# A change to a kernel

A Trainium2 kernel in raw Bass. Each change is traced through the code before it is run; then its result is given, and at the end why.

## The inputs

From the reference program:

~~~python
D_MODEL = 1024
BATCH = 1
SEQ = 128
DEPTH = 2
DEC_BATCH = 1
DEC_SEQ = 512
PAST_LEN = 128
GRID_W = 64
D_SSM = 1024
HEAD_DIM_SSM = 64
N_HEADS_SSM = D_SSM // HEAD_DIM_SSM
N_GROUPS_SSM = 4
D_STATE = 128
D_CONV = 5
SSD_CHUNK = 128
CONV_DIM = D_SSM + 2 * N_GROUPS_SSM * D_STATE
D_GMLP = 1024
N_GROUPS_GMLP = 8
GMLP_GROUP_DIM = D_GMLP // N_GROUPS_GMLP
GMLP_CHUNK = 128
IN_SIZES = (CONV_DIM, D_SSM, 2 * N_HEADS_SSM, D_GMLP, D_GMLP, D_GMLP, D_MODEL, D_MODEL)
D_IN = CONV_DIM + D_SSM + 2 * N_HEADS_SSM + 3 * D_GMLP + 2 * D_MODEL
EPS = 1e-6
kernel_name = 'hybrid_ssd_gmlp_diffusion_step'
_drawn_inputs = setup_inputs
def setup_inputs(seed: int = 0) -> dict:
    key = jax.random.key(seed)
    ks = jax.random.split(key, 24)
    nrm = jax.random.normal
    f32 = jnp.float32
    dt_lo = CONV_DIM + D_SSM
    dt_hi = dt_lo + 2 * N_HEADS_SSM
    w_in = nrm(ks[5], (DEPTH, D_MODEL, D_IN), f32) * D_MODEL ** -0.5
    w_in = w_in.at[:, :, dt_lo:dt_hi].multiply(0.1)
    dt_init = jnp.exp(jax.random.uniform(ks[8], (DEPTH, 2, N_HEADS_SSM), f32,
                                         np.log(1e-3), np.log(1e-1)))
    dt_bias = dt_init + jnp.log(-jnp.expm1(-dt_init))
    return {
        'x_prompt': nrm(ks[0], (BATCH, SEQ, D_MODEL), f32),
        'x_sample': nrm(ks[1], (DEC_BATCH, DEC_SEQ, D_MODEL), f32),
        'state_ssm': 0.5 * nrm(ks[2], (DEC_BATCH, DEPTH, 2, N_HEADS_SSM, HEAD_DIM_SSM, D_STATE), f32),
        'c': nrm(ks[3], (DEC_BATCH, D_MODEL), f32),
        'c_ctx': nrm(ks[4], (D_MODEL,), f32),
        'w_ada': nrm(ks[6], (DEPTH, D_MODEL, 3 * D_MODEL), f32) * 0.5 * D_MODEL ** -0.5,
        'b_ada': 0.01 * nrm(ks[7], (DEPTH, 3 * D_MODEL), f32),
        'norm_w': 1.0 + 0.1 * nrm(ks[9], (DEPTH, D_MODEL), f32),
        'w_in': w_in,
        'conv_w': nrm(ks[10], (DEPTH, D_CONV, CONV_DIM), f32) * D_CONV ** -0.5,
        'conv_b': 0.01 * nrm(ks[11], (DEPTH, CONV_DIM), f32),
        'dt_bias': dt_bias,
        'a_log': jnp.log(jax.random.uniform(ks[12], (DEPTH, 2, N_HEADS_SSM), f32, 1.0, 16.0)),
        'd_skip': 1.0 + 0.1 * nrm(ks[13], (DEPTH, N_HEADS_SSM), f32),
        'ssm_norm_w': 1.0 + 0.1 * nrm(ks[14], (DEPTH, D_SSM), f32),
        'w_out_m': nrm(ks[15], (DEPTH, D_SSM, D_MODEL), f32) * D_SSM ** -0.5,
        'sgu_ln_w': 1.0 + 0.1 * nrm(ks[16], (DEPTH, D_GMLP), f32),
        'sgu_ln_b': 0.1 * nrm(ks[17], (DEPTH, D_GMLP), f32),
        'w_sp': nrm(ks[18], (DEPTH, N_GROUPS_GMLP, GMLP_CHUNK, GMLP_CHUNK), f32) * GMLP_CHUNK ** -0.5,
        'b_sp': 1.0 + 0.1 * nrm(ks[19], (DEPTH, N_GROUPS_GMLP, GMLP_CHUNK), f32),
        'w_out_g': nrm(ks[20], (DEPTH, D_GMLP, D_MODEL), f32) * D_GMLP ** -0.5,
        'w_out': nrm(ks[21], (DEPTH, D_MODEL, D_MODEL), f32) * D_MODEL ** -0.5,
        'final_norm_w': 1.0 + 0.1 * nrm(ks[22], (D_MODEL,), f32),
    }
def setup_inputs(seed=0):
    import zlib
    import numpy as np
    out = dict(_drawn_inputs(seed))
    spreads = {}
    factors = {'conv_b': 2.886,
     'd_skip': 12.576,
     'sgu_ln_w': 5.518,
     'sgu_ln_b': 4.897,
     'b_sp': 5.325,
     'ssm_norm_w': 2.768}
    for name, (base, spread) in spreads.items():
        noise = np.random.default_rng([zlib.crc32(name.encode()), seed]).standard_normal(out[name].shape)
        drawn = base * np.exp(spread * noise) if base else spread * noise
        out[name] = __import__('jax').numpy.asarray(drawn.astype(out[name].dtype))
    for name, factor in factors.items():
        out[name] = (out[name] * factor).astype(out[name].dtype)
    return out
~~~

## The kernel

This version passes the check below. Parts that the changes do not touch are left out, as marked.

~~~python
from contextlib import ExitStack
import concourse.bass as bass
from concourse import mybir
P = 128
DEPTH, DM = 2, 1024
KC = DM // P
CTX, LAT = 128, 512
TOK = CTX + LAT
HALF = TOK // 2
GW, GH = 64, LAT // 64
NCH = TOK // P
NH, HD, NG = 16, 64, 4
# ... lines 13 to 15 left out
PAD = TAPS // 2
CW = CTX + PAD + LAT
LAT0 = CTX + PAD
RAW = CW + 2 * PAD
PITCH = (RAW + 7) // 8 * 8
# ... lines 21 to 26 left out
V_AT = (3, 4, 9, 10, 15, 16, 22, 23)
# ... lines 28 to 34 left out
KS = [k + KC // 2 * half for k in range(KC // 2) for half in (0, 1)]
def accumulator_uses():
    uses, count, at = {}, [0, 0], 0
    def take(key):
        uses[key] = at, count[at]
        count[at] += 1
    for L in range(DEPTH):
        for p in range(NT):
            t = L * NT + p
            if p in V_AT[1::2]:
                uses[t] = uses[t - 1]
                continue
            take(t)
            at = 1 - at
            if p == 0:
                take(("dt", L))
                if L > 0:
                    at = 1 - at
    return uses
ACC_USES = accumulator_uses()
def weight_at(p):
    if p in CONV_AT:
        return 1 + CONV_AT.index(p)
    if p in V_AT:
        return 17 + V_AT.index(p)
    if p >= T_OUT or p < T_G:
        return 1 + p
    if p >= T_M:
        return 51 + 4 * GLM_AT.index(p) if p in GLM_AT else 52 + 4 * OM_AT.index(p)
    if p >= T_ZM:
        return 41 + p - T_ZM
    return 49 + 4 * ((p - T_G) // 2) + (p - T_G) % 2
F32 = mybir.dt.float32
F32R = mybir.dt.float32r
ALU = mybir.AluOpType
ACT = mybir.ActivationFunctionType
AXX = mybir.AxisListType.X
A_UNITS = [(c, g) for g in range(NG) for c in range(NCH)]
B_UNITS = [(c, g) for c in range(NCH) for g in range(NG)]
NU = len(A_UNITS)
# ... lines 75 to 81 stand in the diff
B_AT = [divmod(8 * T_G + 6 * b, 8) for b in range(NU + 2)]
B_AT = [(T_G - 2, 4), (T_G - 1, 8)] + [(p, k + 1) for p, k in B_AT[2:]]
STANDS = sorted([(at, "a", n) for n, at in enumerate(A_AT)]
                + [(PBB_AT, "pbb", 0)]
                + [(at, "sp", n) for n, at in enumerate(SP_AT)] + [(at, "b", n) for n, at in enumerate(B_AT)])
def stands(p):
    return [(at[1], what, n) for at, what, n in STANDS if at[0] == p]
JOBS_FIRST = [(0, q, h) for h in (0, 1) for q in (1, 0)]
NF = len(JOBS_FIRST)
JOBS_LATER = [(0, 2, 0), (0, 2, 1)] + [(1, q, h) for q in (1, 0, 2) for h in (0, 1)]
ADA_AT = [[T_ZM + 3, T_ZM + 5, T_ZM + 7] + [T_M + n for n in range(17)] + [T_OUT + n + 1 for n in range(4)],
          [T_M + n + 1 for n in range(8)]]
ADA_BASE = (0, 24)
JOB_AT = [{T_M + 2: 1, T_M + 6: 2, T_M + 10: 3, T_M + 14: 4, T_OUT + 1: 5, T_OUT + 5: 6}, {T_M + 6: 7, T_M + 10: 8}]
SUMS_AT = {T_OUT: 5, T_OUT + 4: 6}
def ada_step(L, p):
    return ADA_BASE[L] + ADA_AT[L].index(p + 1) if p + 1 in ADA_AT[L] else None
def order_act():
    out = [(8 * (T_UZ + n + 1), "uz", n) for n in range(16)] + [(8 * (T_G + 2 * j + 1), "glg", j) for j in range(8)]
    out += [(8 * p + k + 0.5, what, n) for (p, k), what, n in STANDS if p > T_UZ and what in ("a", "b")]
    out += [(8 * 27 + 4, "root", 0)] + [(8 * p + k + 5, "yghi", j) for j, (p, k) in enumerate(SP_AT)]
    return [(what, n) for at, what, n in sorted(out)]
def order_dve():
    out = [(8 * (T_UZ + n + 1) + 1, "uz", n) for n in range(1, 16, 2)]
    out += [(8 * (T_G + 2 * j + 2) + 1, "og", j) for j in range(8)]
    out += [(8 * p + k, "a", n) for n, (p, k) in enumerate(A_AT) if 9 <= n < NU]
    out += [(8 * 25 + 3 + 3 * c, "bn", c) for c in range(NCH)] + [(8 * 26 + 7.5, "var", 0), (8 * 27 + 5, "rv", 0),
                                                                             (8 * 27 + 1.5, "pbb", 0)]
    out += [(8 * 27 + 6 + 3 * c, "ln", c) for c in range(NCH)] + [(8 * (30 + i) + 1.5, "scan", i) for i in range(6)]
    for j, (p, k) in enumerate(SP_AT):
        out += [(8 * p + k + 4, "sp", j), (8 * p + k + 7, "yglo", j)]
    out += [(8 * p + k, "b", n) for n, (p, k) in enumerate(B_AT)]
    return [(what, n) for at, what, n in sorted(out)]
class Chain:
    def __init__(self, eng, sem):
        self.eng, self.sem, self.n = eng, sem, 0
    def mark(self, ins):
        ins.then_inc(self.sem, 1)
        self.n += 1
        return self.n
    def wait(self, n=None):
        self.eng.wait_ge(self.sem, self.n if n is None else n)
    def link(self, ins):
        self.mark(ins)
        self.wait()
def build(nc, xT, wts, wada, cT, bada, normw, finalw, ssmw, convw, dtb, alog, dskip, lnw, lnb,
# ... lines 128 to 133 stand in the diff
    def region(nbytes):
        at = pos[0]
        pos[0] += (nbytes + 31) // 32 * 32
        assert pos[0] <= nc.sbuf_usable_end, pos[0]
        return at
    def place(name, shape, at, dt=F32):
        return nc.alloc_sbuf_tensor_at(name, shape, dt, offset=at)
    def new(name, shape, dt=F32):
        n = 4
        for s in shape[1:]:
            n *= s
        return place(name, shape, region(n), dt)
    ACTB = KC * TOK * 4
    h_hi = new("h_hi", [P, KC, TOK], F32R)
    r_hl = region(ACTB)
    h_lo = place("h_lo", [P, KC, TOK], r_hl, F32R)
    h_pre = place("h_pre", [P, KC, TOK], r_hl)
    w_st = new("w_st", [P, 2, KC * P])
    w_hi = new("w_hi", [P, 2, KC * P], F32R)
    w_lo = new("w_lo", [P, 2, KC * P], F32R)
    r_v = region(ACTB)
    v_tok = place("v_tok", [P, KC, NCH, P], r_v)
    yg_hi = place("yg_hi", [P, KC, TOK], r_v, F32R)
    mg = place("mg", [P, KC, TOK], r_v)
    xf = place("xf", [P, KC, TOK], r_v)
    mh_lo = place("mh_lo", [P, KC, TOK], r_v, F32R)
    r_uz = region(KC * (TOK + 2) * 4)
    p_lo = place("p_lo", [P, KC, TOK + 2], r_uz, F32R)
    uz = place("uz", [P, KC, TOK], r_uz)
    yg_lo = place("yg_lo", [P, KC, TOK], r_uz, F32R)
    mga = place("mga", [P, KC, TOK], r_uz)
    r_r = region(ACTB)
    mh_hi = place("mh_hi", [P, KC, TOK], r_r, F32R)
    r_x = region(ACTB)
    x_tok = place("x_tok", [P, NCH, DM], r_x)
    xr = place("xr", [P, KC, TOK], r_x)
    r_bc = region(8 * CW * 4)
# ... lines 171 to 178 left out
    xo = place("xo", [P, 2, PITCH], r_t + 20 * PITCH)
# ... lines 180 to 196 left out
    xs = [place(f"xs{i}", [P, NCH, 4, 32], r_c + i * TOK * 4) for i in range(2)]
# ... lines 198 to 246 left out
    def sem(name):
        return ctx.enter_context(nc.semaphore(name))
    w_landed = [sem("w_landed0"), sem("w_landed1")]
    w_split, tile_done, w_go = sem("w_split"), sem("tile_done"), sem("w_go")
    acc_free = [sem("acc_free0"), sem("acc_free1")]
    consts_in, consts_made, x_in = sem("consts_in"), sem("consts_made"), sem("x_in")
    norm_in, x_half = sem("norm_in"), sem("x_half")
    x_stored, out_done, wsp_in = sem("x_stored"), sem("out_done"), sem("wsp_in")
    st_in, st_stored = sem("st_in"), sem("st_stored")
    ada_in = [sem("ada_in0"), sem("ada_in1")]
    ada_used, ada_mm = sem("ada_used"), sem("ada_mm")
    pre_in = [sem(f"pre_in{i}") for i in range(2 * NF)]
    row_mm, row_out, job_read = sem("row_mm"), sem("row_out"), sem("job_read")
    c_in, ct_ready, sc_ready = sem("c_in"), sem("ct_ready"), sem("sc_ready")
    sq_ready, sq_used, ssq_ready, stat_ready = sem("sq_ready"), sem("sq_used"), sem("ssq_ready"), sem("stat_ready")
    root_ready, rstd_ready, rbc_ready = sem("root_ready"), sem("rstd_ready"), sem("rbc_ready")
    hpre_ready, hhi_ready, h_ready = sem("hpre_ready"), sem("hhi_ready"), sem("h_ready")
    dte_arg, dte_ready = sem("dte_arg"), sem("dte_ready")
    dtu_ready, dtl_ready = sem("dtu_ready"), sem("dtl_ready")
    ea_ready, diag_ready, ea_mm = sem("ea_ready"), sem("diag_ready"), sem("ea_mm")
    tmT_ready, tm_ready, cum_mm = sem("tmT_ready"), sem("tm_ready"), sem("cum_mm")
    cum_stored, cum_in = sem("cum_stored"), [sem("cum_in0"), sem("cum_in1")]
    cumT_mm, cum_ready, ex_arg, ex_ready = sem("cumT_mm"), sem("cum_ready"), sem("ex_arg"), sem("ex_ready")
    pads_ready, cv_ready, cvt_ready, conv_done = sem("pads_ready"), sem("cv_ready"), sem("cvt_ready"), sem("conv_done")
    xs_in, xt_done, ln_ready = [sem("xs_in0"), sem("xs_in1")], sem("xt_done"), sem("ln_ready")
    bt_mm, bt_ready, xw_ready, s_mm, s_out = sem("bt_mm"), sem("bt_ready"), sem("xw_ready"), sem("s_mm"), sem("s_out")
    scan_done, vvar, vroot = sem("scan_done"), sem("vvar"), sem("vroot")
    fbg_ready, t_ready, d_ready, e_ready = sem("fbg_ready"), sem("t_ready"), sem("d_ready"), sem("e_ready")
    gm_ready, gb_ready = sem("gm_ready"), sem("gb_ready")
    m_ready, y_out = sem("m_ready"), sem("y_out")
    zt_ready = sem("zt_ready")
    pbb_mm, pbb_ready, sp_mm, sp_used = sem("pbb_mm"), sem("pbb_ready"), sem("sp_mm"), sem("sp_used")
    ya_ready, yghi_ready, yg_ready = sem("ya_ready"), sem("yghi_ready"), sem("yg_ready")
    y2_ready, ymhi_ready, ym_ready = sem("y2_ready"), sem("ymhi_ready"), sem("ym_ready")
    ry_ready, gt_ready, mg_ready, mhi_ready, mh_ready = sem("ry_ready"), sem("gt_ready"), sem("mg_ready"), sem("mhi_ready"), sem("mh_ready")
    amul_ready, rs_ready = sem("amul_ready"), sem("rs_ready")
    phi_ready, plo_ready, sh_ready = sem("phi_ready"), sem("plo_ready"), sem("sh_ready")
    part_ready, part_out, sum_ready = sem("part_ready"), sem("part_out"), sem("sum_ready")
    dtrow_ready, raw_ready = sem("dtrow_ready"), sem("raw_ready")
    sel_ready, v_made, sums_made = sem("sel_ready"), sem("v_made"), sem("sums_made")
# ... lines 287 to 292 stand in the diff
    s_act, s_dve, s_pool = sem("s_act"), sem("s_dve"), sem("s_pool")
    def ada_first(n):
        return ada_pre[:, n, :, :] if n < 4 * NF - 1 else ada_st[:, 0, :, :]
    def job_rows(n):
        return acc[n][:, 0, :] if n < 2 else X[2][:, :]
    def acc_of(t):
        return acc[ACC_USES[t][0]]
    def f(ap):
        return ap.bitcast(F32)
    def chunk_off(c):
        return 0 if c == 0 else LAT0 + P * (c - 1)
    def xcols(pair, c):
        return pair[1][:, 0:P] if c == 0 else pair[0][:, P * (c - 1):P * c]
    def sq_base(n):
        return 7 * n - max(n - 1, 0) // 2
    def evacuated(eng, t):
        eng.wait_ge(acc_free[ACC_USES[t][0]], ACC_USES[t][1] + 1)
    def raw_buf(p):
        return c_buf[2 if p in ("dt", 2) else 3]
    def halves(buf):
        return buf[:, 0:TOK].rearrange("p (b n) -> p b n", b=2)
    def store_y(eng, n):
        part, (k0, k1) = [(part, ks) for part in range(len(LAST)) for ks in LAST_KS[part]][n]
        rows = slice(P * LAST[part][0], P * LAST[part][1])
        eng.dma_start(yT[:, k0:k1, rows], xr[:, k0:k1, rows]).then_inc(out_done, 16)
    block = ctx.enter_context(nc.Block())
    @block.sync
    def _(sp):
        def weight(t, slot):
            L, p = divmod(t, NT)
            at = L * (N_TILES) + weight_at(p)
            dst, src = w_st[:, slot, :], wts[at, :, :]
            if p in V_AT:
                n, half = KC * P // 2, V_AT.index(p) % 2
                dst = dst.rearrange("p (t n) -> p t n", t=2)
                src = wts[at - half:at - half + 2, :, n * half:n * (half + 1)].rearrange("t p n -> p t n")
            sp.dma_start(dst, src).then_inc(w_landed[slot], 16)
        def ada(n):
            if n >= 2:
                sp.wait_ge(ada_used, n - 1)
            L, q, hf = JOBS_LATER[n // 4]
            sp.dma_start(ada_st[:, n % 2, :, :], wada[L, q, hf, n % 4, :, :, :]).then_inc(ada_in[n % 2], 16)
        def dt_weight(L):
            sp.dma_start(dtw[:, :, :], wts[L * (N_TILES), :, :].rearrange("p (k n) -> p k n", n=P)[:, :, 0:32])\
                .then_inc(dtw_in, 16)
        def x_gather(L, j):
            if j >= 2:
# ... lines 340 to 350 stand in the diff
                dst = dst[0:32] if dst is dtb_sb else dst[:]
                sp.dma_start(dst, src).then_inc(consts_in, 16)
        sp.dma_start(c_sb[:, :, :], cT).then_inc(c_in, 16)
        sp.dma_start(xr[:, 0:KC // 2, :], xT[:, 0:KC // 2, :]).then_inc(x_half, 16)
        sp.dma_start(xr[:, KC // 2:KC, :], xT[:, KC // 2:KC, :]).then_inc(x_in, 16)
        sp.dma_start(bada_sb[:, :, :], bada).then_inc(norm_in, 16)
        sp.dma_start(normw_sb[:, :, :], normw).then_inc(norm_in, 16)
        sp.dma_start(ea[:, :], alog).then_inc(norm_in, 16)
        for n in range(4 * NF):
            L, q, hf = JOBS_FIRST[n // 4]
            sp.dma_start(ada_first(n), wada[L, q, hf, n % 4, :, :, :]).then_inc(pre_in[n // 2], 16)
            if n == 7:
                dt_weight(0)
                weight(0, 0)
        weight(1, 1)
        load_consts()
        for t in range(2, DEPTH * NT):
            L, p = divmod(t, NT)
            sp.wait_ge(w_split, WQ * (t - 1))
            weight(t, t % 2)
            if p in XG_AT:
                x_gather(L, XG_AT[p])
            j = (p - T_G - 5) // 2
            if 0 <= j < KC and p == T_G + 2 * j + 5:
                evacuated(sp, L * NT + T_G + 2 * j + 1)
                sp.dma_start(mga_dram[:, j, :], c_buf[(1, 4)[j % 2]][:, :]).then_inc(mga_out[j % 2], 16)
            if p == T_ZM + 1:
                sp.wait_ge(tile_done, L * NT + T_ZM)
                for half in xf_stored:
                    sp.wait_ge(half, 32 * KC // 2 * (L + 1))
                for i, k in enumerate((slice(0, KC // 2), slice(KC // 2, KC))):
                    sp.dma_start(xf[:, k, :], xf_dram[:, k, :]).then_inc(xf_in[i], 16)
            if p == T_ZM + 5:
                sp.wait_ge(tile_done, L * NT + T_ZM)
                for half in mga_out:
                    sp.wait_ge(half, 16 * KC // 2 * (L + 1))
                sp.dma_start(mga[:, :, :], mga_dram).then_inc(mga_in, 16)
            if L < DEPTH - 1 and p == T_OUT + 3:
                evacuated(sp, L * NT + OM_AT[KC - 1])
                dt_weight(L + 1)
            for i in range(len(ADA_AT[L])):
                if p == (ADA_AT[L][i - 2] + 3 if i >= 2 else T_ZM + 3):
                    if i == 0:
                        sp.wait_ge(y_out, NU * (L + 1))
                    ada(ADA_BASE[L] + i)
        for n in (0, 1, 2, 3, 4, 6, 8):
            sp.wait_ge(fin_ready, n + 1)
            store_y(sp, n)
        sp.wait_ge(out_done, 16 * sum(len(ks) for ks in LAST_KS))
        sp.wait_ge(st_stored, 32 * NG * DEPTH)
        sp.wait_ge(x_stored, 16)
# ... lines 402 to 446 left out
    def _(pe):
# ... lines 448 to 452 left out
        def v_tile(t, half, ready=None, hooks=()):
            j = V_AT.index(t % NT) // 2
            if half == 0:
# ... lines 456 to 461 left out
            for i in range(KC // 2):
                k = KC // 2 * half + i
# ... lines 464 to 502 left out
        def dt_part(L, half):
            a = acc_of(("dt", L))
            if half == 0:
                acc_ready(("dt", L))
            pe.wait_ge(dts_ready, 2 * L + half + 1)
            for hf, at, n, v in ((0, 0, CTX, 0), (0, CTX, HALF - CTX, 1), (1, 0, HALF, 1)):
                for j in range(DTG):
                    k = DTG * half + j
                    mm(a[32 * j:32 * j + 32, hf, at:at + n], dts[:, k, v, :], xr[:, k, hf * HALF + at:hf * HALF + at + n],
                       start=(half == 0 and at == 0), stop=(half == 1 and hf == 0 and at > 0))
# ... lines 513 to 740 left out
        for L in range(DEPTH):
            T0 = L * NT
            h = (h_hi, h_lo)
            def stand(what, n):
                return lambda: {"a": lambda: a_burst(L, n),
                                "pbb": lambda: pbb_products(L),
                                "sp": lambda: spatial(L, n), "b": lambda: b_burst(L, n)}[what]()
            def within(p):
                return [(k, stand(what, n)) for k, what, n in stands(p)]
            if L == 0:
                opening(*h)
            else:
# ... lines 753 to 755 left out
                for half in range(2):
                    dt_part(L, half)
# ... lines 758 to 797 left out
    def _(act):
# ... lines 799 to 802 left out
        def pieces(a, dst_ctx, dst_lat, L):
            n0 = (HALF - CTX) // GW
# ... lines 805 to 808 left out
            return [(dst_ctx, a[:, 0, 0:CTX]),
                    (lat[:, 0:n0, :], a[:, 0, CTX:HALF].rearrange("p (r w) -> p r w", w=GW)),
# ... lines 811 to 821 left out
        def rs_copy(n):
            act.wait_ge(rbc_ready, n + 1)
            A(c_buf[4][:, CTX:TOK], X[0][:, :], ACT.Copy)
            A(c_buf[4][:, 0:CTX], X[1][:, 0:P], ACT.Copy).then_inc(rs_ready, 1)
        def warm_root():
            own.link(A(warm[:, :], eps_sb[:, :], ACT.Sqrt))
        def square(n, k, src):
# ... lines 829 to 832 left out
            A(c_buf[2 + k % 2][:, :], src, ACT.Square).then_inc(sq_ready, 1)
# ... lines 834 to 851 left out
        for L in range(DEPTH):
            T0 = L * NT
            def h_high(k):
                act.wait_ge(hpre_ready, 8 * L + k + 1)
                for v, cols in ((0, slice(0, CTX)), (1, slice(CTX, TOK))):
# ... lines 857 to 864 left out
            def raw_row(i):
                r = raw[:, i % 2, :]
                return r[:, PAD:PAD + CTX], r[:, PAD + LAT0:PAD + LAT0 + LAT]
            dt_row = c_buf[0][:, 0:CTX], c_buf[0][:, CTX:TOK]
# ... lines 869 to 886 left out
            else:
# ... lines 888 to 891 left out
                def raw_conv(p):
                    evacuated(act, T0 + p)
                    for n, (dst, src) in enumerate(pieces(halves(raw_buf(p)), *raw_row(p), L)):
                        last = A(dst, src, ACT.Identity, bias=bsh[:, p, min(n, 1):min(n, 1) + 1])
                    last.then_inc(raw_ready, 1)
                raw_conv(0)
                evacuated(act, ("dt", L))
                for n, (dst, src) in enumerate(pieces(halves(raw_buf("dt")), *dt_row, L)):
                    last = A(dst, src, ACT.Identity, bias=bsh[:, RAWT, min(n, 1):min(n, 1) + 1])
                last.then_inc(dtrow_ready, 1)
                for k in range(1, KC):
                    h_high(k)
            def a_copies(a):
                if a > 0:
                    c, g = A_UNITS[a - 1]
                    n = NU * L + a
                    act.wait_ge(s_mm, n)
                    cols = slice(g * GC, (g + 1) * GC)
                    if c == 0:
                        if g > 0 or L > 0:
                            act.wait_ge(st_stored, 32 * (NG * L + g))
                        A(ctx_st[:, :], X[3][:, :], ACT.Copy).then_inc(s_out, 1)
                        act.wait_ge(s_out, n)
                        for d in range(2):
                            act.dma_start(st_out[L, d, :, cols], ctx_st[:, d * GC:(d + 1) * GC])\
                                .then_inc(st_stored, 16)
                    else:
                        if c < NCH - 1:
                            last = A(states[2 * c][:, cols], X[3][:, 0:GC], ACT.Copy)
                        if c > 1:
                            last = A(states[2 * (c - 2) + 1][:, cols], X[3][:, GC:2 * GC], ACT.Copy)
                        last.then_inc(s_out, 1)
                if a < NU:
                    n = NU * L + a
                    act.wait_ge(bt_mm, n + 1)
                    if a >= 2:
                        act.wait_ge(s_mm, n - 1)
# ... lines 929 to 936 stand in the diff
                if n > 0:
                    act.wait_ge(conv_done, n)
                if CONV_AT[i] in XS_AT:
                    x_store(XS_AT[CONV_AT[i]])
                A(cvt[:, 0:CW], cv[:, i % 2, 0:CW], ACT.Tanh).then_inc(cvt_ready, 1)
            def copies(p):
                for k, what, n in stands(p):
                    if what == "a":
                        a_copies(n)
            for p in range(T_UZ):
                t = T0 + p
                if L == 0 or p >= RAWT:
                    act.wait_ge(tile_done, t + 1)
                if p in V_AT:
                    j, half = divmod(V_AT.index(p), 2)
                    if half == 1:
                        g = slice(2 * j, 2 * j + 2)
                        free(t, A(v_tok[:, g, 0:NCH - 1, :].rearrange("p g c n -> p c g n"),
                                  acc_of(t)[:, :, :].rearrange("p b (c g n) -> p (b c) g n", c=2, n=P),
                                  ACT.Gelu_apprx_tanh))
                        A(v_tok[:, g, NCH - 1, :], X[V_BANK[j]][:, 2 * P:4 * P].rearrange("p (g n) -> p g n", n=P),
                          ACT.Gelu_apprx_tanh).then_inc(v_made, 1)
                    if L > 0 and p == RAWT + 1:
                        conv_tanh(NRAW - 1)
                    if p in XS_AT:
                        x_store(XS_AT[p])
                    copies(p + 1)
                    continue
                i = CONV_AT.index(p)
                if L > 0 and i < NRAW:
                    if i > 0:
                        raw_conv(p)
                        conv_tanh(i - 1)
                        (dt_exp, dt_log)[i - 1]()
                        copies(p + 1)
                    continue
                if i >= 2:
                    act.wait_ge(cv_ready, NCONV * L + i - 1)
                else:
                    act.wait_ge(pads_ready, L + 1)
                for dst, src in pieces(acc_of(t), *raw_row(i), L):
                    last = A(dst, src, ACT.Copy)
                free(t, last)
                if i == (4, 5)[L]:
                    act.wait_ge(cum_ready, L + 1)
                    for d in range(2):
                        act.dma_start(cum_dram[L, NH * d:NH * (d + 1), :], cum_t[32 * d:32 * d + NH, :])\
                            .then_inc(cum_stored, 16)
                    act.wait_ge(ex_arg, L + 1)
                    A(ex[:, :, :, :], ex[:, :, :, :], ACT.Exp).then_inc(ex_ready, 1)
                    for rows in (slice(0, NH), slice(64, 64 + NH)):
                        A(c_buf[4][rows, :], cum_t[rows, :], ACT.Exp).then_inc(exr_ready, 1)
                    act.wait_ge(exr_ready, 2 * (L + 1))
                    for d in range(2):
                        act.dma_start(ex_dram[L, :, d, :, :], c_buf[4][64 * d:64 * d + NH, :]).then_inc(ex_stored, 16)
                if i == 9:
                    act.dma_start(lnb_sb[:, :], lnb[L:L + 1, :].rearrange("l (k p) -> p (l k)", p=P),
                                  allow_slow_non_contiguous=True).then_inc(wsp_in, 16)
                    act.dma_start(states[0][:, :], h0[L, 0, :, :]).then_inc(st_in, 16)
                    act.dma_start(states[2 * (NCH - 2) + 1][:, :], h0[L, 1, :, :]).then_inc(st_in, 16)
                if L == 0 and i == 1:
                    dt_exp()
# ... lines 999 to 1004 stand in the diff
            def load_cum(b):
                c, g = B_UNITS[b]
                for d in range(2):
                    h = NH * d + HPG * g
                    act.dma_start(cum_bc[b % 2][:, d, :, :],
                                  cum_dram[L, h:h + HPG, P * c:P * (c + 1)].partition_broadcast(P))\
                        .then_inc(cum_in[b % 2], 16)
            def load_ex(u):
                c, g = B_UNITS[u]
                rows = ex_dram[L, g, :, :, P * c:P * (c + 1)].rearrange("d (i e) t -> e (d i) t", e=2)
                for e in range(2):
                    act.dma_start(ex_bc[u % 2][HD * e:HD * (e + 1), :, :].rearrange("p d (i t) -> p (d i) t", t=P),
                                  rows[e].partition_broadcast(HD)).then_inc(ex_in[u % 2], 16)
            for what, n in order_act():
                if what == "a":
                    a_copies(n)
                elif what == "root":
                    act.wait_ge(vvar, L + 1)
                    A(rv[:, :, :], mv[:, :, 1:2], ACT.Sqrt, bias=eps_sb[:, 0:1]).then_inc(vroot, 1)
                elif what == "yghi":
                    act.wait_ge(ya_ready, 8 * L + n + 1)
                    A(yg_hi[:, n, :], c_buf[4][:, :], ACT.Copy).then_inc(yghi_ready, 1)
                elif what == "uz":
                    t = T0 + T_UZ + n
                    act.wait_ge(tile_done, t + 1)
                    if n % 2 == 0:
                        free(t, A(halves(uz[:, n // 2, :]), acc_of(t)[:, :, 0:HALF], ACT.Gelu_apprx_tanh))
                    else:
                        if n > 1:
                            evacuated(act, t - 2)
                        else:
                            act.wait_ge(xt_done, 8 * (L + 1))
                        A(halves(c_buf[0]), acc_of(t)[:, :, 0:HALF], ACT.Tanh, scale=0.5).then_inc(zt_ready, 1)
                    if n == 12:
                        act.wait_ge(cum_stored, 32 * (L + 1))
                        act.wait_ge(ex_stored, 32 * (L + 1))
                        act.wait_ge(scan_done, L + 1)
                        load_cum(0)
                        load_cum(1)
                elif what == "glg":
# ... lines 1045 to 1089 left out
            for j in range(8):
# ... lines 1091 to 1102 left out
                if j == 1:
                    act.wait_ge(rbc_ready, 2 * L + 2)
                    A(c_buf[2][:, CTX:TOK], X[0][:, :], ACT.Copy, scale=0.5)
                    A(c_buf[2][:, 0:CTX], X[1][:, 0:P], ACT.Copy, scale=0.5).then_inc(ry_ready, 1)
# ... lines 1107 to 1109 left out
            for j in range(8):
# ... lines 1111 to 1135 left out
                if L < DEPTH - 1:
                    act.wait_ge(amul_ready, L + 3)
                    for v, cols in ((0, slice(0, CTX)), (1, slice(CTX, TOK))):
# ... lines 1139 to 1147 left out
    def _(dve):
# ... lines 1149 to 1154 left out
        def ada(n):
            job, part = n // 4, n % 4
            src = ada_st[:, n % 2, :, :]
# ... lines 1158 to 1162 left out
            for kk in range(2):
                k = 2 * part + kk
                for v in range(2):
                    o, w, s = ada_acc[job % 2][:, v, :], src[:, kk, :], sc[:, 1, k, v:v + 1]
# ... lines 1167 to 1198 left out
        def add_square(n, k):
            dve.wait_ge(sq_ready, 8 * n + k + 1)
            src = c_buf[2 + k % 2][:, :]
            ins = nc.vector.tensor_copy(ssq[:, :], src) if k == 0 else TT(ssq[:, :], ssq[:, :], src, ALU.add)
# ... lines 1203 to 1230 left out
        for L in range(DEPTH):
            T0 = L * NT
            for at in (0, PAD + CTX, RAW - PAD):
                last = nc.vector.memset(raw[:, :, at:at + PAD], 0.0)
            last.then_inc(pads_ready, 1)
            SEG = ((0, slice(0, CTX), X[1][:, 0:CTX]), (1, slice(CTX, TOK), X[0][:, 0:LAT]))
# ... lines 1237 to 1263 left out
            if L == 0:
                dve.wait_ge(rbc_ready, 1)
                for half in range(2):
                    k0 = KC // 2 * half
                    if half == 1:
# ... lines 1269 to 1277 left out
                    job_out(2 * half + 1)
# ... lines 1279 to 1323 left out
                own.link(TT(e, e, u, ALU.mult))
                own.link(TT(lu, lu, e, ALU.subtract))
                own.link(STT(out=tm[:, :, 0:32], in0=dtv, scalar=0.0, in1=lu, op0=ALU.max, op1=ALU.add))
                STT(out=tm[:, :, 32:64], in0=tm[:, :, 0:32], scalar=-1.0,
                    in1=ea_bc[:, L, :].unsqueeze(1).broadcast_to([P, NCH, 32]), op0=ALU.mult, op1=ALU.mult)\
                    .then_inc(tm_ready, 1)
            def decay_args():
                dve.wait_ge(cum_mm, L + 1)
                cf = X[3][:, 0:80].rearrange("p (c h) -> p c h", h=NH)
                eb = X[3][:, 80:160].rearrange("p (c h) -> p c h", h=NH)
                tot = X[3][:, 160:320].rearrange("p (c d h) -> p d c h", d=2, h=NH)
                TS(ncf[:, :, :], cf, -1.0, None, ALU.mult)
                nc.vector.tensor_copy(ebs[:, :, :], eb)
                nc.vector.tensor_copy(ex[:, 1, :, :], eb)
                nc.vector.tensor_copy(ex[:, 2, :, :], tot[:, 0])
                own.link(nc.vector.tensor_copy(ex[:, 3, :, :], tot[:, 1]))
                TT(ex[:, 0, :, :], ex[:, 2, :, :], ncf[:, :, :], ALU.add).then_inc(ex_arg, 1)
            def cum_rows():
                for at, sign in ((0, 1.0), (32, -1.0), (64, 1.0)):
                    rows = slice(at, at + NH)
                    TS(cum_t[rows, P:TOK], X[2][rows, :], sign, None, ALU.mult)
                    last = TS(cum_t[rows, 0:P], X[3][rows, 320:320 + P], sign, None, ALU.mult)
                last.then_inc(cum_ready, 1)
            def state_weights():
                dve.wait_ge(ex_ready, L + 1)
                for d in range(2):
                    last = TT(ex[:, d, :, :], ex[:, d, :, :], tm[:, :, NH * d:NH * (d + 1)], ALU.mult)
                own.link(last)
            def a_unit(a):
                c, g = A_UNITS[a]
                n = NU * L + a
                dve.wait_ge(xt_done, 8 * L + 2 * g + 2)
                if a >= 2:
                    dve.wait_ge(s_mm, n - 1)
                xg = x_tok[:, c, g * GC:(g + 1) * GC].rearrange("p (h w) -> p h w", w=HD)
                for d in range(2):
                    last = TT(xw[:, a % 2, d, :, :], xg, per_head(ex[:, d, c, HPG * g:HPG * (g + 1)], HD), ALU.mult)
                last.then_inc(xw_ready, 1)
# ... lines 1362 to 1368 stand in the diff
                ch = (i + 8) % NCONV
                if L > 0 and i < NRAW:
                    dve.wait_ge(raw_ready, NRAW * (L - 1) + i + 1)
                else:
                    evacuated(dve, T0 + CONV_AT[i])
                w = convw_sb[:, L, ch, :]
                r, o = raw[:, i % 2, :], cv[:, i % 2, 0:CW]
                own.link(TS(o, r[:, PAD:PAD + CW], w[:, PAD:PAD + 1], w[:, TAPS:TAPS + 1], ALU.mult, ALU.add))
                for tap in (0, 1, 3, 4):
                    ins = STT(out=o, in0=r[:, tap:tap + CW], scalar=w[:, tap:tap + 1], in1=o,
                              op0=ALU.mult, op1=ALU.add)
                    if tap < 4:
                        own.link(ins)
                    else:
                        ins.then_inc(cv_ready, 1)
                if L > 0 and i == 1:
                    dt_plus()
                dve.wait_ge(cvt_ready, NCONV * L + i + 1)
                if i < 8:
                    dst = bc[:, i, :]
# ... lines 1389 to 1394 stand in the diff
                if i == 0:
                    dt_abs()
                    if L == 0:
                        dve.wait_ge(ea_mm, 1)
                        own.link(nc.vector.tensor_copy(ea_bc[:, :, :],
                                                       X[3][:, 0:32 * DEPTH].rearrange("p (l h) -> p l h", h=32)))
                if L == 0 and i == 0:
                    dt_plus()
                if i == L:
                    dt_finish()
                if i == (2, 3)[L]:
                    decay_args()
# ... lines 1407 to 1416 stand in the diff
                    dve.wait_ge(st_in, 32 * (L + 1))
                    dve.wait_ge(s_out, NU * (L + 1))
                if n >= 2:
                    own.wait()
                c = 1 + i if d == 0 else NCH - 1 - i
                frm = states[2 * (c - 1) + d]
                to = states[2 * c] if d == 0 else states[2 * (c - 2) + 1]
                own.link(TT(scan_tmp[:, :].rearrange("p (h w) -> p h w", w=HD),
                            frm[:, :].rearrange("p (h w) -> p h w", w=HD),
                            per_head(ex[:, 2 + d, c, :], HD), ALU.mult))
                ins = TT(to[:, :], to[:, :], scan_tmp[:, :], ALU.add)
                if n == 5:
                    ins.then_inc(scan_done, 1)
                else:
                    own.link(ins)
            def sgu(j):
                n = 8 * L + j
                dve.wait_ge(sp_mm, n + 1)
                if j == 0:
                    dve.wait_ge(ex_stored, 32 * (L + 1))
                else:
                    dve.wait_ge(yghi_ready, n)
                    dve.wait_ge(yg_ready, n)
                STT(out=c_buf[4][:, CTX:TOK].rearrange("p (c n) -> p c n", n=P),
                    in0=X[0][:, :].rearrange("p (c n) -> p c n", n=P), scalar=lnw_sb[:, L, j:j + 1],
                    in1=pbb[:, j, :].unsqueeze(1).broadcast_to([P, NCH - 1, P]), op0=ALU.mult, op1=ALU.add)
                STT(out=c_buf[4][:, 0:CTX], in0=X[1][:, 0:P], scalar=lnw_sb[:, L, j:j + 1], in1=pbb[:, j, :],
                    op0=ALU.mult, op1=ALU.add).then_inc(sp_used, 1)
                dve.wait_ge(sp_used, n + 1)
                own.wait()
                STT(out=c_buf[4][:, :], in0=c_buf[4][:, :], scalar=0.5, in1=uz[:, j, :],
                    op0=ALU.mult, op1=ALU.mult).then_inc(ya_ready, 1)
            def masked(b):
                s = (b - 1) % 2
                dve.wait_ge(e_ready, NU * L + b)
                if b >= 3:
                    dve.wait_ge(fbg_ready, (NU + 2) * L + b + b % 2)
# ... lines 1454 to 1499 left out
            for what, n in order_dve():
                if what == "a":
                    a_unit(n)
                elif what == "bn":
# ... lines 1504 to 1508 left out
                elif what == "var":
# ... lines 1510 to 1513 left out
                elif what == "pbb":
# ... lines 1515 to 1520 left out
                elif what == "rv":
                    dve.wait_ge(vroot, L + 1)
                    own.link(nc.vector.reciprocal(rv[:, :, :], rv[:, :, :]))
                elif what == "ln":
                    TS(v_tok[:, :, n, :], v_tok[:, :, n, :], mv[:, n, 0:1], rv[:, n, 0:1], ALU.subtract, ALU.mult)\
                        .then_inc(ln_ready, 1)
                elif what == "scan":
                    scan(n)
                elif what == "uz":
# ... lines 1530 to 1538 left out
                elif what == "sp":
                    sgu(n)
                elif what == "yglo":
                    dve.wait_ge(yghi_ready, 8 * L + n + 1)
                    TT(yg_lo[:, n, :], c_buf[4][:, :], f(yg_hi[:, n, :]), ALU.subtract).then_inc(yg_ready, 1)
                elif what == "og":
# ... lines 1545 to 1571 left out
            for j in range(8):
# ... lines 1573 to 1588 left out
                else:
                    z = c_buf[1][:, 0:CTX]
                    STT(out=z, in0=y[:, 0:CTX], scalar=0.5, in1=z, op0=ALU.mult, op1=ALU.mult)
                    z = c_buf[1][:, CTX:TOK].rearrange("p (r w) -> p r w", w=GW)
                    STT(out=z, in0=y[:, CTX:TOK].rearrange("p (w r) -> p r w", r=GH), scalar=0.5, in1=z,
# ... lines 1594 to 1629 left out
            for j in range(8):
# ... lines 1631 to 1635 left out
                for v, cols, src in ((0, slice(0, CTX), acc_of(t)[:, 0, 0:CTX]),
                                     (1, slice(CTX, n0), acc_of(t)[:, 0, CTX:HALF]),
                                     (1, slice(n0, TOK), acc_of(t)[:, 1, 0:HALF])):
                    last = STT(out=xr[:, j, cols], in0=src, scalar=mods[:, 3 * L + 2, v, j:j + 1],
# ... lines 1640 to 1648 left out
                if L < DEPTH - 1:
                    dve.wait_ge(phi_ready, 8 * L + j + 1)
                    for v, cols in ((0, slice(0, CTX)), (1, slice(CTX, TOK))):
# ... lines 1652 to 1678 left out
        last_evac(0, 0, 0, slice(0, CTX))
        last_evac(1, 0, CTX, slice(CTX, 3 * P)).then_inc(last_out, 1)
# ... lines 1681 to 1695 left out
def kernel(**inputs):
# ... lines 1697 to 1702 left out
        L, _, n = w.shape
# ... lines 1704 to 1736 left out
    aps = {k: nc.dram_tensor(f"in_{k}", v.shape, F32, kind="ExternalInput").ap() for k, v in ins.items()}
    yT = nc.dram_tensor("yT", (P, KC, TOK), F32, kind="ExternalOutput").ap()
    st = nc.dram_tensor("st", (DEPTH, 2, P, DM), F32, kind="ExternalOutput").ap()
    x_mid = nc.dram_tensor("x_mid", (P, KC, TOK), F32, kind="Internal").ap()
    cum_dram = nc.dram_tensor("cum_dram", (DEPTH, 2 * NH, TOK), F32, kind="Internal").ap()
# ... lines 1742 to 1745 left out
    return (np.ascontiguousarray(y[None, :CTX]), np.ascontiguousarray(y[None, CTX:]), np.ascontiguousarray(new))
~~~

## The check

Each version is built for the chip and then run in the instruction-level simulator with its race detector on. The run must end, and the outputs must be finite and agree with the reference within bounds. A version can fail by a data race, a semaphore race, a deadlock, NaN or inf, wrong values, a read of memory that it has not written, or a refusal by the build. The simulator fills memory that was never written with NaN and refuses most reads of bytes that still belong to an earlier tile.

## Change 1, to the kernel above

~~~diff
--- before.py
+++ after.py
@@ -75,7 +75,9 @@
 A_AT = [(18 + a, 2) for a in range(7)] + [(25 + a // 3, 2 + 3 * (a % 3)) for a in range(14)]
 XS_AT = {p + 1: j for j, p in enumerate(CONV_AT[8:])}
 XG_AT = {p + 5: j for j, p in enumerate(CONV_AT[8:])}
-XT_AT = {10: (0, 1, 2), 13: (3,), 14: (4,), 15: (5, 6, 7)}
+READY_AT = {10: (("x", 0), ("x", 1), ("a", 0), ("a", 1), ("x", 2)), 11: (("a", 2),), 12: (("a", 3),),
+            13: (("x", 3), ("a", 4)), 14: (("x", 4),),
+            15: (("x", 5), ("a", 5), ("a", 6), ("x", 6), ("a", 7), ("x", 7), ("a", 8))}
 V_BANK = (1, 1, 3, 1)
 PBB_AT = (26, 8)
 SP_AT = [(29, 4), (30, 4), (31, 4), (33, 4), (35, 4), (37, 4), (38, 6), (39, 6)]
@@ -128,6 +130,7 @@
           wsp, bsp, h0, yT, st_out, x_mid, cum_dram):
     ctx = ExitStack()
     mga_dram = nc.dram_tensor("mga_dram", (P, KC, TOK), F32, kind="Internal").ap()
+    xs_dram = nc.dram_tensor("xs_dram", (KC, NCH, P, P), F32, kind="Internal").ap()
     xf_dram = nc.dram_tensor("xf_dram", (P, KC, TOK), F32, kind="Internal").ap()
     ex_dram = nc.dram_tensor("ex_dram", (DEPTH, NG, 2, HPG, TOK), F32, kind="Internal").ap()
     pos = [1152]
@@ -287,6 +290,7 @@
     dtw_in, dts_ready, dt_done = sem("dtw_in"), sem("dts_ready"), sem("dt_done")
     last_half, last_out = sem("last_half"), sem("last_out")
     exr_ready, ex_stored, ex_in = sem("exr_ready"), sem("ex_stored"), [sem("ex_in0"), sem("ex_in1")]
+    xs_stored = [sem("xs_stored0"), sem("xs_stored1")]
     xf_stored, xf_in = [sem("xf_stored0"), sem("xf_stored1")], [sem("xf_in0"), sem("xf_in1")]
     fin_ready, mga_in, fw_ready = sem("fin_ready"), sem("mga_in"), sem("fw_ready")
     mga_out = [sem("mga_out0"), sem("mga_out1")]
@@ -340,11 +344,13 @@
                 sp.wait_ge(xt_done, 8 * L + j - 1)
             else:
                 sp.wait_ge(tmT_ready, L + 1)
-            sp.wait_ge(xf_stored[j % 2], 32 * (KC // 2 * L + j // 2 + 1))
-            src = xf_dram[:, j, :].rearrange("(b f) (c q t) -> b q f c t", f=32, q=4, t=32)
-            for b in range(4):
-                for q in range(4):
-                    sp.dma_start(xs[j % 2][32 * q:32 * (q + 1), :, b, :], src[b, q]).then_inc(xs_in[j % 2], 16)
+            sp.wait_ge(xs_stored[j % 2], 32 * (KC // 2 * L + j // 2 + 1))
+            src = xs_dram[j, :, :, :].rearrange("c (b f) (q t) -> q f (c b) t", f=32, t=32)
+            for q in range(4):
+                sp.dma_start(xs[j % 2][32 * q:32 * (q + 1), :, :, :].rearrange("p c b t -> p (c b) t"), src[q])\
+                    .then_inc(xs_in[j % 2], 16)
+            sp.dma_start(xf_dram[:, j, 0:CTX], xo[:, j % 2, 0:CTX]).then_inc(xf_stored[j % 2], 16)
+            sp.dma_start(xf_dram[:, j, CTX:TOK], xo[:, j % 2, LAT0:LAT0 + LAT]).then_inc(xf_stored[j % 2], 16)
         def load_consts():
             for dst, src in ((convw_sb, convw), (dtb_sb, dtb), (finalw_sb, finalw), (ssmw_sb, ssmw),
                              (dskip_sb, dskip), (lnw_sb, lnw)):
@@ -929,8 +935,9 @@
                     A(bt[:, a % 2, :], X[2][:, 0:P], ACT.Copy).then_inc(bt_ready, 1)
             def x_store(j):
                 act.wait_ge(conv_done, NCONV * L + 9 + j)
-                act.dma_start(xf_dram[:, j, 0:CTX], xo[:, j % 2, 0:CTX]).then_inc(xf_stored[j % 2], 16)
-                act.dma_start(xf_dram[:, j, CTX:TOK], xo[:, j % 2, LAT0:LAT0 + LAT]).then_inc(xf_stored[j % 2], 16)
+                act.dma_start(xs_dram[j, 0, :, :], xo[:, j % 2, 0:CTX]).then_inc(xs_stored[j % 2], 16)
+                act.dma_start(xs_dram[j, 1:NCH, :, :].rearrange("c p n -> p c n"),
+                              xo[:, j % 2, LAT0:LAT0 + LAT].rearrange("p (c n) -> p c n", n=P)).then_inc(xs_stored[j % 2], 16)
             def conv_tanh(i):
                 n = NCONV * L + i
                 act.wait_ge(cv_ready, n + 1)
@@ -999,6 +1006,8 @@
                     dt_log()
                 copies(p + 1)
                 conv_tanh(i)
+            for half in xf_stored:
+                act.wait_ge(half, 32 * KC // 2 * (L + 1))
             act.dma_start(wsp_sb[:, :, :], wsp[L, :, :, :]).then_inc(wsp_in, 16)
             act.dma_start(pbb[:, :, :].rearrange("p g n -> p (g n)"), bsp[L:L + 1, :].partition_broadcast(P))\
                 .then_inc(wsp_in, 16)
@@ -1362,7 +1371,7 @@
             def x_turn(j):
                 if L > 0 and j == 0:
                     dve.wait_ge(x_stored, 16)
-                dve.wait_ge(xs_in[j % 2], 256 * (KC // 2 * L + j // 2 + 1))
+                dve.wait_ge(xs_in[j % 2], 64 * (KC // 2 * L + j // 2 + 1))
                 nc.vector.transpose(x_tok[:, :, P * j:P * (j + 1)], xs[j % 2][:, :, :, :].rearrange("p c b t -> p (c b t)"))\
                     .then_inc(xt_done, 1)
             for i in range(NCONV):
@@ -1389,6 +1398,7 @@
                 else:
                     dst = xo[:, i % 2, 0:CW]
                     if i >= 10:
+                        dve.wait_ge(xs_stored[i % 2], 32 * (KC // 2 * L + (i - 10) // 2 + 1))
                         dve.wait_ge(xf_stored[i % 2], 32 * (KC // 2 * L + (i - 10) // 2 + 1))
                 STT(out=dst, in0=cvt[:, 0:CW], scalar=1.0, in1=cv[:, i % 2, 0:CW],
                     op0=ALU.add, op1=ALU.mult).then_inc(conv_done, 1)
@@ -1407,10 +1417,8 @@
                     cum_rows()
                 if i == (5, 6)[L]:
                     state_weights()
-                for j in XT_AT.get(i, ()):
-                    x_turn(j)
-                for a in {10: (0, 1), 11: (2,), 12: (3,), 13: (4,), 14: (5, 6), 15: (7, 8)}.get(i, ()):
-                    a_unit(a)
+                for what, n in READY_AT.get(i, ()):
+                    {"x": x_turn, "a": a_unit}[what](n)
             def scan(n):
                 i, d = divmod(n, 2)
                 if n == 0:
~~~

### Trace

1. Hunks in order.
- `XT_AT` becomes `READY_AT`: the same x turns, with a-units interleaved. Units 5 and 6 go from i=14/15 positions `14: (5, 6)` to i=15.
- `xs_dram` (8, 5, 128, 128) is a new DRAM tensor.
- `xs_stored` is a new pair of semaphores.
- `x_gather` reads `xs_dram` with four DMAs instead of sixteen, then SP issues the two `xf_dram` stores from `xo`.
- `x_store` on ACT writes `xs_dram`.
- ACT waits on both `xf_stored` before the `wsp_sb` load.
- `x_turn` waits 64 per use instead of 256.
- DVE also waits `xs_stored` before it rewrites `xo`.
- The loops at the end of the conv body follow `READY_AT`.

2. Layout. Old: `xs[32q+f, c, b, t]` = x at partition 32b+f, token 128c+32q+t. New stores put `xo` partition p, token 128c+n at `xs_dram[j, c, p, n]`: chunk 0 from columns 0:128, chunks 1 to 4 from 130:642. The view `"c (b f) (q t) -> q f (c b) t"` gives c a stride of 16384 and b a stride of 4096 with 4 trips, so (c b) merges to 20 steps of 4096. For q=1, element (f, 4c+b, t) is partition 32b+f, token 128c+32+t. The destination merges c and b over a contiguous 640 elements. The values match. The SBUF side takes partitions from dim 0 alone, as the Trainium skill's SBUF page requires, and the last dim stays contiguous on both sides.

3. Counts. Four gathers of 16 give 64, matching `64 * (KC // 2 * L + j // 2 + 1)`: j=0 64, j=7 256, layer 1 j=7 512. `xs_stored` gets 32 per j. `xf_stored` still gets 32 per j; four j per slot give 128 per layer, matching `32 * KC // 2 * (L + 1)`.

4. Can counts of two uses mix? The DMA page warns that DMAs sharing a semaphore in flight blur its value. The stores for j+2 read an `xo` slot that DVE rewrites only after `xs_stored` and `xf_stored` hold j's full count: i=10 waits for j=0, i=13 for j=3, i=15 for j=5. So j's stores have landed before j+2's start. Gather j+2 waits `xt_done` ≥ 8L+j+1, past turn j, which waited on all of gather j. Between layers, the new ACT wait covers j=6 and j=7 of `xf_stored`, and the turns imply `xs_stored`. No mixing is found.

5. Memory order. SP reads `xo` after waiting `xs_stored`, which follows ACT's `conv_done` wait; DVE's write is therefore visible. Layer 1's `xs_dram` writes follow layer 0's turns through DVE's `conv_done`. Layer 0's `xf_dram` load is on SP itself. The layer 1 store also follows the later layer work: the loaded `xf` must be used for layer 0's y before `xr`, the next h and layer 1's convolution exist. The consuming wait on `xf_in` is in left-out lines.

6. Does the SP store form a cycle with the DVE wait? From `V_AT`, conv tiles are 0,1,2,5-8,11-14,17-21, so `XG_AT` is 17:0, 18:1, 19:2, 22:3, 23:4, 24:5, 25:6, 26:7. SP at t needs tiles up to t-2 split; assuming a double-buffered split, that needs about tile t-4 finished (the splitter is left out).
- i=10 waits j=0, SP at 17, tile 13 finished; the conv input already needed tile 14 evacuated.
- i=11 waits j=1, SP at 18, tile 14; tile 17 is evacuated.
- i=12 waits j=2, SP at 19, tile 15; tile 18 is evacuated.
- i=13 waits j=3, SP at 22, tile 18; tile 19 is evacuated. The gather needs `xt_done` ≥ 2, from i=10.
- i=14 waits j=4, SP at 23, tile 19; tile 20 is evacuated, and turn 2 ran at i=10.
- i=15 waits j=5, SP at 24, tile 20; tile 21 is evacuated, and turn 3 ran at i=13. ACT's `x_store(5)` at p=20 came before `conv_tanh(15)`.
Every one has its predecessors earlier.

7. The moved a-units. `A_AT` has 21 entries, and `a_copies(a)` reads product a-1, so burst n carries product n-1. Units 0 and 1 at i=10 need `xt_done` 2, given by x0 and x1 just before, and no `s_mm`. x2 follows; gather 2 needs ACT's `x_store(2)`, satisfied by conv 10's `conv_done`. Unit 4 at i=13 waits for burst 3 in tile 21, as before. At i=15, `conv_tanh(15)` comes after ACT's `a_copies(4)`, which needs burst 4's product 3: unit 3 exists. So delaying unit 5 does not hold it up. Unit 5 needs `s_mm` ≥ 4, burst 4. Unit 6 needs burst 5 in tile 23, product 4, present. x6 needs SP at 25 and turn 4. Unit 7 needs burst 6 in tile 24, product 5, just made. x7 needs SP at 26 and turn 5. Unit 8 needs burst 7 in tile 25, product 6, present.

8. Does ACT's new wait stall that chain? Before it come `x_store(7)` at p=22 (conv 15 done), and p=23 with `copies(24)`, which runs `a_copies(6)`. That needs product 5, hence unit 5: it runs before x6 and depends on no later ACT work. The wait then needs SP's stores 6 and 7: gather 7 asks `xt_done` ≥ 6 and tiles through 24 split, hence about tile 22 done. Unit 8 wants burst 7, tile 25, whose accumulator is freed by V tile 23's gelu, before the wait. The wait does not depend on unit 8. No cycle.

9. Reads at DVE hazards: each unit waits `xt_done` for its x columns even on its own engine, so the DVE page's warning about same-engine reads is met. x2 writes columns 256:384 while units 0 and 1 read 0:256. `xw` slot reuse stays under `s_mm`.

10. Reuse of `xo` bytes after the turns is the remaining question. Formerly `xt_done` implied the `xf_dram` stores had landed; now SP's stores of j=6 and 7 can outlive it. ACT's DMAs and gelu/tanh work after the new wait are covered, as are scan (waits `s_out` from later ACT copies) and the uz multiplies (fed by `zt_ready`). The DVE `bn` step runs earlier, but its buffer placement is left out; nothing printed puts it over `xo`. Two more semaphores are taken, and no SBUF is added.

11. Forecast: no fault follows from printed lines. The riskiest new access is SP's late read of `xo`, closed against DVE's rewrite by `dve.wait_ge(xf_stored[i % 2], ...)` and against later reuse by ACT's `act.wait_ge(half, 32 * KC // 2 * (L + 1))`. A race over a hidden overlay would be the next likeliest result. A pass is expected.

Verdict before the run: it passes the check (chance of passing: 82 in 100).

### Result

The version passed the check. It also gave the right result on a Trainium2 chip.

## Why change 1 passed

A near version failed with a data race:

~~~text
RaceCondition: Single-core race (core 0)
WRITE(pbb_84) without proper synchronization with prior op READ(xo_74) that updates xf_stored0 to 112, but this WRITE only waited on xf_stored0 >= 96. Both are SDMA packets (numbered per (queue, engine) ring, over the whole run, in the order their producers registered them): prior is packets on HWDGE queue of SP (qSPDynamicHW) engines 0,1,2,3,4,5,6,7,8,9,10,11,12,13,14,15 (#95 on engine 0); current is packets on HWDGE queue of Activation (qActDynamicHW) engines 0,1,2,3,4,5,6,7,8,9,10,11,12,13,14,15 (#28 on engine 0): different DMA queues, and nothing but a waited semaphore orders packets acros [cut]
[cut]
~~~

From that version to this one:

~~~diff
--- before.py
+++ after.py
@@ -1007,4 +1007,6 @@
                 copies(p + 1)
                 conv_tanh(i)
+            for half in xf_stored:
+                act.wait_ge(half, 32 * KC // 2 * (L + 1))
             act.dma_start(wsp_sb[:, :, :], wsp[L, :, :, :]).then_inc(wsp_in, 16)
             act.dma_start(pbb[:, :, :].rearrange("p g n -> p (g n)"), bsp[L:L + 1, :].partition_broadcast(P))\
~~~

The place that could most easily break is the tail of the new SP stores. `x_gather` now issues the `xf_dram` reads of `xo`, while ACT loads `pbb` from its own queue. The near version's message shows that the `pbb` load writes bytes an `xo` read still uses, so the two buffers overlap; the placement of `pbb` is not printed.

The READ is the one that takes `xf_stored0` to 112, the first of the two stores for j=6 (96 after j=4, 128 after j=6). The WRITE had only reached 96, the amount DVE's `dve.wait_ge(xf_stored[i % 2], ...)` asks for at i=14. Nothing waited for j=6 before the `pbb` load: SP's own wait for 128 at `T_ZM + 1` comes ahead of the `xf` load and does not hold ACT back.

The added loop waits for `32 * KC // 2 * (L + 1)`, 128 in layer 0 and 256 in layer 1, on both halves, before the `wsp_sb` and `pbb` loads. That covers j=6 and j=7.

In the earlier passing kernel these stores sat on ACT's own queue, ahead of the `pbb` load; likely the checker took that queue order as enough.

The deciding rule is in the message, and the DMA page agrees across queues: only a waited completion semaphore orders the DMAs. The version with the wait also gave the right result on the chip.

The trace in hindsight. The forecast was right. Step 10 decided it: it saw that "SP's stores of j=6 and 7 can outlive" the turns, and step 11 named the ACT wait that closes this. Recounting 64 per gather, 32 per store pair and 128 per layer on each `xf_stored` agrees with the code. Step 6 assumed a double-buffered splitter, and step 8 placed the accumulator release without the lines of the PE program. Step 10 said the `bn` step "runs earlier", which the printed lines do not establish, and left open which buffers lie over `xo`. The near message settles that `pbb` does, and the pass found no race or deadlock in the remaining left-out parts.

To carry over. When a DMA that reads a buffer moves to another engine's queue, find every later writer of those bytes, overlays included, and check that a wait covers the last use of each slot, not only the uses that the loop's own reuse waits cover.
